# A change to a kernel

A Trainium2 kernel in raw Bass. Each change is traced through the code before it is run; then its result is given, and at the end why.

## The inputs

From the reference program:

~~~python
D_MODEL = 1024
BATCH = 1
SEQ = 256
DEPTH = 2
N_MIXERS = 2
HEAD_DIM = 64
N_HEADS = D_MODEL // HEAD_DIM
N_RWKV = (DEPTH + 1) // 2
N_MOBA = DEPTH // 2
DECAY_LORA = max(32, int(round(1.8 * D_MODEL ** 0.5 / 32)) * 32)
AAA_LORA = max(32, int(round(1.8 * D_MODEL ** 0.5 / 32)) * 32)
GATE_LORA = max(32, int(round(0.6 * D_MODEL ** 0.8 / 32)) * 32)
GN_EPS = HEAD_DIM * 1e-5
MOBA_BLOCK = 256
MOBA_TOPK = 3
Q_CHUNK = 128
ROPE_THETA = 10000.0
D_FF = -(-8 * D_MODEL // (3 * 256)) * 256
ALPHA = (2 * DEPTH) ** 0.25
BETA = (8 * DEPTH) ** -0.25
LN_EPS = 1e-5
DEPTH_2 = 1
N_MEM = 256
D_MIX = D_MODEL
ML_HEADS = 4
ML_DH = D_MIX // 2 // ML_HEADS
ML_W = ML_HEADS * ML_DH
ML_CHUNK = 64
CONV_W = 4
FX_HEADS = 8
FX_DH = (D_MIX - ML_W) // FX_HEADS
FX_W = FX_HEADS * FX_DH
Q_BLOCK = 128
X_HEADS = 4
X_DH = D_MODEL // X_HEADS
D_FF_2 = 4 * D_MODEL
EPS = 1e-6
IN_SIZES = (2 * ML_W, ML_W, ML_W, ML_HEADS, ML_HEADS, FX_W, FX_W, FX_W, FX_HEADS)
def setup_inputs(seed=0):
    out = dict(first_inputs(seed))
    for name, value in second_inputs(seed + 1).items():
        if name != "x":
            out[name + "_2"] = value
    return out
def setup_inputs(seed=0):
    import zlib
    import numpy as np
    out = dict(_drawn_inputs(seed))
    spreads = {}
    factors = {'rwkv_w1': 7.351,
     'rwkv_w2': 7.217,
     'rwkv_a0': 5.047,
     'rwkv_k_k': 7.266,
     'rwkv_k_a': 4.284,
     'rwkv_gn_g': 4.895,
     'rwkv_gn_b': 7.794,
     'ml_conv_b_2': 8.0,
     'ml_b_i_2': 64.0,
     'ml_b_f_2': 31.176,
     'fx_b_f_2': 26.648,
     'ln_x_2': 5.053,
     'ln_mem_2': 3.577}
    for name, (base, spread) in spreads.items():
        noise = np.random.default_rng([zlib.crc32(name.encode()), seed]).standard_normal(out[name].shape)
        drawn = base * np.exp(spread * noise) if base else spread * noise
        out[name] = __import__('jax').numpy.asarray(drawn.astype(out[name].dtype))
    for name, factor in factors.items():
        out[name] = (out[name] * factor).astype(out[name].dtype)
    return out
~~~

## The kernel

This version passes the check below. Parts that the changes do not touch are left out, as marked.

~~~python
from contextlib import ExitStack
import numpy as np
import concourse.bass as bass
from concourse import mybir
F32 = mybir.dt.float32
F32R = mybir.dt.float32r
ALU = mybir.AluOpType
ACT = mybir.ActivationFunctionType
AX_X = mybir.AxisListType.X
P = 128
T = 256
TT = T // P
C = 1024
KT = C // P
HD = 64
# ... lines 16 to 18 left out
WS = 3
ALPHA = (2 * 2) ** 0.25
# ... lines 21 to 56 left out
def weight_plan():
    plan, start = [], {}
    def section(name, slabs):
# ... lines 60 to 100 left out
PCOL = {}
for _name, _n in PARAMS:
    PCOL[_name] = sum(n for _, n in PARAMS[:len(PCOL)])
N_PARAMS = sum(n for _, n in PARAMS)
# ... lines 105 to 110 left out
    at, out = 0, {}
# ... lines 112 to 116 left out
def over(ap, n):
    return ap.unsqueeze(1).broadcast_to([ap.shape[0], n, ap.shape[1]])
def along(ap, n):
    return ap.unsqueeze(2).broadcast_to([ap.shape[0], ap.shape[1], n])
# ... lines 121 to 123 left out
def build(nc, d, out, upto=99):
    plan, first = weight_plan()
    n_slabs = len(plan)
    with ExitStack() as ctx:
        def sb(name, shape, dt=F32, where=None):
            return (where or ctx).enter_context(nc.sbuf_tensor(name, shape, dt))
        def sem(name):
            return ctx.enter_context(nc.semaphore(name))
        ps = ctx.enter_context(nc.psum_tensor("ps", [P, 8, 512], F32))
# ... lines 133 to 135 left out
        x_tm = sb("x_tm", [P, TT, C])
# ... lines 137 to 140 left out
        par = sb("par", [P, N_PARAMS])
        stats = sb("stats", [P, TT, 2, 6])
        mv = sb("mv", [P, TT, 2])
        sd = sb("sd", [P, TT])
        rstd = sb("rstd", [P, TT])
        shift = sb("shift", [P, TT])
        square = sb("square", [P, 4])
        eps_c = sb("eps_c", [P, 3])
# ... lines 149 to 151 left out
        ident = base_c[:, 0:P]
# ... lines 153 to 212 left out
        a_m = ctx.enter_context(ExitStack())
        x_hi = sb("x_hi", [P, KT, T], F32R, a_m)
        x_lo = sb("x_lo", [P, KT, T], F32R, a_m)
        xn = sb("xn", [P, TT, C], where=a_m)
        x_fm = sb("x_fm", [P, KT, T], where=a_m)
        gain = sb("gain", [P, 2, C], where=a_m)
# ... lines 219 to 224 stand in the diff
        gate_bi = sb("gate_bi", [36, 1], where=a_m)
        gate_hi, gate_lo = (mix_lo[:, n:n + 2, :].rearrange("p a b -> p (a b)")[:, 0:36 * KT].rearrange("p (k n) -> p k n", k=KT)
                            for n in (4, 6))
        gi_s, gst_s = mix_hi[:, 6, :], mix_hi[:, 7, :]
# ... lines 229 to 241 left out
        with ExitStack() as a:
            conv_out = sb("conv_out", [P, KT, T], where=a)
            ml_v = sb("ml_v", [P, TT, 512], where=a)
            ml_o = sb("ml_o", [P, TT, 512], where=a)
            fx_q = sb("fx_q", [P, 4, T], where=a)
            fx_k = sb("fx_k", [P, 4, T], where=a)
            fx_v = sb("fx_v", [P, TT, 512], where=a)
            se_s = sb("se_s", [P, 4, 3 * P], where=a)
            se_p = sb("se_p", [P, 4, 3 * P], where=a)
            bias = sb("bias", [P, 4, 3 * P], where=a)
            zf, za, ones_t, gi = (sb(n, [12, T], where=a) for n in ("zf", "za", "ones_t", "gi"))
            gst = sb("gst", [HD, T], where=a)
            tc = sb("tc", [P, TT, HD], where=a)
            em = sb("em", [P, 8], where=a)
# ... lines 256 to 261 stand in the diff
            xq_fm = sb("xq_fm", [P, KT, T], where=a)
            cr_s = sb("cr_s", [P, 4, 512], where=a)
            cr_p = sb("cr_p", [P, 4, 512], where=a)
# ... lines 265 to 267 left out
        hi_done, lo_done, slab_done = sem("hi_done"), sem("lo_done"), sem("slab_done")
        dve_step, act_step, pool_step = sem("dve_step"), sem("act_step"), sem("pool_step")
# ... lines 270 to 352 left out
        stat_ready, sd_ready, xn_ready, tr_ready, xfm_ready, xhi_ready, xlo_ready, xtm_ready = (
            sem(n) for n in ("stat_ready", "sd_ready", "xn_ready", "tr_ready", "xfm_ready", "xhi_ready",
                             "xlo_ready", "xtm_ready"))
        gain_loaded = sem("gain_loaded")
        ffn_act, ffn_taken, hid_hi_done, hid_ready = (
            sem(n) for n in ("ffn_act", "ffn_taken", "hid_hi_done", "hid_ready"))
        p_taken = sem("p_taken")
# ... lines 360 to 367 left out
            sem(n) for n in ("conv_ready", "silu_ready", "gate_mm", "gate_abs", "gate_ln", "gate_rows", "gate_tr",
                             "gate_cols", "em_ready"))
        row_ready, row_taken, w_ready, ml_var, ml_sd, ml_ready, ml_tr, ml_fm = (
# ... lines 371 to 376 stand in the diff
            ("mix0", ("ln_mix_g", 0), ("ln_mix_b", 0), 0, True), ("ffn0", ("ln_ffn_g", 0), ("ln_ffn_b", 0), 0, True),
            ("mix1", ("ln_mix_g", KT), ("ln_mix_b", KT), 0, True), ("ffn1", ("ln_ffn_g", KT), ("ln_ffn_b", KT), 0, True),
            ("ln1", ("ln1_2", 0), None, 2, False), ("mem", ("ln_mem_2", 0), None, 2, False),
# ... lines 380 to 386 stand in the diff
        def k_order(q):
            return [(k, KT * FM_NORMS.index(q) + n) for k, n in (PARTS_ORDER if q in BY_PARTS else IN_ORDER)]
        def feature_bank(q, k):
            return (6, 7, 0, 1)[k // 2] if q in (0, 2, 7) else 4 + k // 2
        def feature_tile(q, k):
            return ps[:, feature_bank(q, k), T * (k % 2):T * (k % 2) + T]
# ... lines 393 to 399 left out
        P_FIRST = {"qkv": 0, "ml_qk": 12, "ml_v": 16, "ml_o": 18, "fx_qk": 20, "fx_v": 24, "x_k": 26, "x_v": 30, "x_q": 34}
# ... lines 401 to 417 left out
            def link(ins):
                count[0] += 1
                ins.then_inc(s, 1)
                eng.wait_ge(s, count[0])
# ... lines 422 to 424 left out
        def _(sp):
            def load_g(g):
# ... lines 427 to 432 left out
                for dst, src in ((gn_g, d["gn_g"]), (gn_b, d["gn_b"])):
                    sp.dma_start(dst[:, :], src[:, at].partition_broadcast(P)).then_inc(gn_loaded, 16)
# ... lines 435 to 469 left out
        def _(act):
# ... lines 471 to 483 left out
            def take_proj(i):
# ... lines 485 to 489 left out
                else:
                    dst = (r_fm, k_fm)[n]
# ... lines 492 to 498 left out
            def scale(q, ks=slice(0, KT)):
                if q in (2, 3):
                    act.wait_ge(mix_hi_done, q)
                    act.wait_ge(mix_lo_done, q)
                elif q in (4, 5):
                    act.wait_ge(lora1_mm, 1)
                for k in range(ks.start, ks.stop):
                    at = KT * MIXES[q][1] + k
                    nc.scalar.activation(mixed[:, q % 2, k, :], xt[:, k, :], ACT.Copy,
                                         scale=less_mu[:, at:at + 1]).then_inc(scaled_ready, 1)
# ... lines 509 to 559 left out
            def key_scale(g):
# ... lines 561 to 564 left out
                for m in range(2):
                    ins = nc.scalar.activation(kmod[:, 2 * m:2 * m + 2, :], av[:, 4 * g + 2 * m:4 * g + 2 * m + 2, :], ACT.Identity,
                                               scale=pcol("rwkv_k_a", 2 * g + m),
                                               bias=one_less_ka[:, 2 * g + m:2 * g + m + 1])
# ... lines 569 to 579 left out
            def decay(g):
                for m in range(2):
                    ins = nc.scalar.activation(mid_step[:, m:m + 1], mid_plus[:, 2 * m + 1:2 * m + 2], ACT.Identity, scale=-1.0,
                                               bias=mid_plus[:, 2 * m:2 * m + 1])
                link(ins)
                nc.scalar.activation(first_decay[:, :], mid_plus[:, :], ACT.Exp)
                for m in range(2):
                    nc.scalar.activation(sdec[:, g, m:m + 1], cum[:, 2 * m, P - 1:P], ACT.Exp, scale=-DECAY,
                                         bias=mid_step[:, m:m + 1])
# ... lines 589 to 745 left out
            def after(i, r=0, per=0):
                hi(i + WS, r, per)
            def deviation(q, t):
                e = NORMS[q][3]
                act.wait_ge(stat_ready, STATS_BEFORE[q] + t + 1)
                nc.scalar.activation(sd[:, t:t + 1], mv[:, t, 1:2], ACT.Sqrt, bias=eps_c[:, e:e + 1]).then_inc(sd_ready, 1)
            def squares_of_all(q, t, src):
                e = NORMS[q][3]
                link(nc.scalar.activation(xn[:, t, :], src[:, t, :], ACT.Square, accum_out=square[:, t:t + 1]))
                nc.scalar.activation(sd[:, t:t + 1], square[:, t:t + 1], ACT.Sqrt, scale=1.0 / C,
                                     bias=eps_c[:, e:e + 1]).then_inc(sd_ready, 1)
            def squares_of_half(q, n):
                e = NORMS[q][3]
                act.wait_ge(stat_ready, STATS_BEFORE[q] + n + 2)
                at = slice(512 * n, 512 * n + 512)
                link(nc.scalar.activation(xn[:, 1, at], x_tm[:, 1, at], ACT.Square, accum_out=square[:, 1 + n:2 + n]))
                if n:
                    nc.scalar.activation(sd[:, 1:2], square[:, 2:3], ACT.Sqrt, scale=1.0 / C,
                                         bias=square[:, 3:4]).then_inc(sd_ready, 1)
                else:
                    link(nc.scalar.activation(square[:, 3:4], square[:, 1:2], ACT.Identity, scale=1.0 / C,
                                              bias=eps_c[:, e:e + 1]))
            def normalized(q, t, src):
                act.wait_ge(rstd_ready, 2 * q + t + 1)
                at = slice(512, C) if t else slice(0, C)
                if NORMS[q][4]:
                    ins = nc.scalar.activation(xn[:, t, at], src[:, t, at], ACT.Identity, scale=rstd[:, t:t + 1],
                                               bias=shift[:, t:t + 1])
                else:
                    ins = nc.scalar.activation(xn[:, t, at], src[:, t, at], ACT.Copy, scale=rstd[:, t:t + 1])
                ins.then_inc(xn_act if t else xn0_ready, 1)
            def to_features(q, k):
                name, g_at, b_at, e, mean = NORMS[q]
# ... lines 779 to 784 stand in the diff
                return nc.scalar.activation(x_fm[:, k, :], feature_tile(q, k), ACT.Copy, scale=pcol(g_at[0], g_at[1] + k))
            def high_part(k, n):
                nc.scalar.copy(x_hi[:, k:k + n, :], x_fm[:, k:k + n, :]).then_inc(xhi_ready, n)
            def features(q):
                if q not in BY_PARTS:
                    for k in range(KT):
                        to_features(q, k).then_inc(xhi_ready, 1)
                    return
                for k in range(2):
                    link(to_features(q, k))
                    high_part(k, 1)
                act.wait_ge(xfm_ready, 2 * FM_NORMS.index(q) + 1)
                high_part(2, 2)
                to_features(q, 6)
                link(to_features(q, 7))
                high_part(6, 2)
                act.wait_ge(xfm_ready, 2 * FM_NORMS.index(q) + 2)
                high_part(4, 2)
            def late_squares(q):
                e, n = NORMS[q][3], FM_NORMS.index(q)
                for t in range(TT):
                    act.wait_ge(xn_act if t else xn0_ready, n + 1)
                    link(nc.scalar.activation(xn[:, t, :], x_tm[:, t, :], ACT.Square, accum_out=square[:, t:t + 1]))
                    nc.scalar.activation(sd[:, t:t + 1], square[:, t:t + 1], ACT.Identity if q == 7 else ACT.Sqrt,
                                         scale=1.0 / C, bias=eps_c[:, e:e + 1]).then_inc(sd_ready, 1)
            def norm(q, second=None):
                if NORMS[q][4]:
                    for t in range(TT):
                        deviation(q, t)
# ... lines 814 to 819 stand in the diff
                    for n in range(2):
                        squares_of_half(q, n)
                    return
                features(q)
# ... lines 824 to 839 stand in the diff
                else:
                    act.wait_ge(slab_done, first["rkv"] + 12)
                    act.wait_ge(y_ready, 5)
                for n, s in enumerate(("g", "b")):
                    nc.scalar.dma_start(gain[:, n, :], d[f"{which}_{s}"][layer:layer + 1, :].partition_broadcast(P))\
                        .then_inc(gain_loaded, 16)
            def ffn(name):
                s0, n, h0, per, rounds = FFN[name]
                slabs = per * (2 if name == "ff2" else 3)
                def step(j, r=0):
                    up, down = ffn_slabs(name, j)
                    if j < n:
                        act.wait_ge(slab_done, up[0] + 1 + r * slabs)
# ... lines 853 to 861 left out
                        if j >= 2:
                            act.wait_ge(slab_done, ffn_slabs(name, j - 1)[1] + 1 + r * slabs)
# ... lines 864 to 877 left out
            def take(n, i, dst, scale=1.0):
                act.wait_ge(slab_done, i + 1)
                nc.scalar.activation(dst, ps[:, n % 3, :].rearrange("p (a b) -> p a b", a=2), ACT.Copy,
                                     scale=scale).then_inc(p_taken, 1)
                after(i)
            def exps(u, s, tiles):
                act.wait_ge(masked_ready, u + 1 - (4 if u >= U_ML else 0))
                for t, c0, c1 in tiles:
                    ins = nc.scalar.activation(s[:, u % 4, c0:c1], s[:, u % 4, c0:c1], ACT.Exp,
                                               scale=rstd[:, t:t + 1] if u >= U_X else 1.0, bias=mx[:, 2 * (u % 4) + t:2 * (u % 4) + t + 1],
                                               accum_out=sm[:, 2 * (u % 4) + t:2 * (u % 4) + t + 1])
# ... lines 889 to 903 left out
            nc.scalar.dma_start(gate_bf[:, :], d["gate_b"][0:12]).then_inc(late_loaded, 16)
            nc.scalar.dma_start(gate_bi[32:36, :], d["gate_b"][12:16]).then_inc(late_loaded, 16)
# ... lines 906 to 935 left out
            norm(2, first["moba_o"] + 2 + WS)
            load_gain("mix", 1, 2)
            act.wait_ge(late_loaded, 64)
            act.wait_ge(slab_done, first["moba_o"] + 4)
            nc.scalar.copy(gate_hi[:, :, 0:12], gate_w[:, :, 0:12])
            nc.scalar.copy(gate_hi[:, :, 32:36], gate_w[:, :, 12:16]).then_inc(gate_w_hi, 1)
# ... lines 942 to 988 stand in the diff
                z = ps[:, MEMORY_BANK[n], :].rearrange("p (a b) -> p a b", a=2)
                dst = gain[:, :, 256 * j:256 * j + 256] if n >= 4 else xk_fm[:, 2 * j:2 * j + 2, 0:T]
                nc.scalar.copy(dst, z).then_inc(p_taken, 1)
# ... lines 992 to 994 left out
            for u in range(4):
                act.wait_ge(row_taken, u + 1)
                nc.scalar.activation(bias[:, u, :], bias[:, u, :], ACT.Exp).then_inc(w_ready, 1)
# ... lines 998 to 1006 left out
            nc.scalar.activation(ml_rs[:, :], ml_rs[:, :], ACT.Sqrt, scale=1.0 / P, bias=eps_c[:, 2:3]).then_inc(ml_sd, 1)
# ... lines 1008 to 1060 left out
        def _(pool):
# ... lines 1062 to 1114 left out
            def gain_offset(q, t, n):
                at = slice(512 * n, 512 * n + 512)
                plink(nc.gpsimd.tensor_tensor(x_tm[:, t, at], xn[:, t, at], gain[:, 0, at], ALU.mult))
                ins = nc.gpsimd.tensor_tensor(x_tm[:, t, at], x_tm[:, t, at], gain[:, 1, at], ALU.add)
                if n:
                    ins.then_inc(xtm_ready, 1)
            for q in range(3):
                pool.wait_ge(xlo_ready, KT * FM_NORMS.index(q) + KT)
                pool.wait_ge(gain_loaded, 32 * (q + 1))
                for t in range(TT):
                    for n in range(2):
                        if q == 1:
                            pool.wait_ge(o_ready, t + 1)
# ... lines 1128 to 1133 stand in the diff
            V = nc.vector
            for n, e in enumerate((LN_EPS, GN_EPS, RMS_EPS)):
                ins = V.memset(eps_c[:, n:n + 1], e)
            link(ins)
            def lo(i, r=0, per=0):
# ... lines 1139 to 1147 left out
                V.tensor_tensor(w_lo[:, i % WS, :], w_raw[:, i % RAW, :], w_hi[:, i % WS, :].bitcast(F32),
                                ALU.subtract).then_inc(lo_done, 1)
# ... lines 1150 to 1156 left out
            def mix_low(n, q, dst, high, k=slice(0, KT)):
                dve.wait_ge(mix_hi_done, n + 1 + (k.stop == KT))
                V.tensor_tensor(dst[:, k, :], mixed[:, q % 2, k, :], high[:, k, :].bitcast(F32),
                                ALU.subtract).then_inc(mix_lo_done, 1)
# ... lines 1161 to 1354 left out
            def after(i, r=0, per=0):
                lo(i + WS, r, per)
            def add_product(src, scale, t, n, last_slab, product, base=0):
                if t and n:
                    dve.wait_ge(slab_done, last_slab + 1)
                else:
                    dve.wait_ge(bank_done, 3 * (product - 1) + 2 * t + n + 1)
                at = src[:, t, 512 * n:512 * n + 512]
                if product == 7:
                    return V.scalar_tensor_tensor(at, ps[:, base + 2 * t + n, :], rstd[:, t:t + 1], at, ALU.mult, ALU.add)
                return V.scalar_tensor_tensor(at, at, scale, ps[:, base + 2 * t + n, :], ALU.mult, ALU.add)
            def half_statistics(t, n):
                return V.bn_stats(stats[:, t, n, :], x_tm[:, t, 512 * n:512 * n + 512])
            def mean_variance(t):
                V.bn_aggr(mv[:, t, :], stats[:, t, :, :].rearrange("p a b -> p (a b)")).then_inc(stat_ready, 1)
# ... lines 1370 to 1376 stand in the diff
                ins.then_inc(rstd_ready, 1)
            def normalized(q, t, at, src):
                dve.wait_ge(rstd_ready, 2 * q + t + 1)
                if NORMS[q][4]:
                    ins = V.tensor_scalar(xn[:, t, at], src[:, t, at], mv[:, t, 0:1], rstd[:, t:t + 1],
                                          ALU.subtract, ALU.mult)
                else:
                    ins = V.tensor_scalar(xn[:, t, at], src[:, t, at], rstd[:, t:t + 1], None, ALU.mult)
                ins.then_inc(xn_dve if t else xn0_ready, 1)
# ... lines 1386 to 1391 stand in the diff
                return V.tensor_scalar(x_fm[:, k, :], feature_tile(q, k), pcol(g_at[0], g_at[1] + k), None, ALU.mult)
            def low_part(q, k, n, ready):
                dve.wait_ge(xhi_ready, KT * FM_NORMS.index(q) + ready)
                V.tensor_tensor(x_lo[:, k:k + n, :], x_fm[:, k:k + n, :], x_hi[:, k:k + n, :].bitcast(F32), ALU.subtract)\
                 .then_inc(xlo_ready, n)
            def features(q, ks=range(KT)):
                if q not in BY_PARTS:
                    g_at = NORMS[q][1]
                    for k in ks:
                        dve.wait_ge(xhi_ready, KT * FM_NORMS.index(q) + 2 * (k // 2) + 2)
                        V.scalar_tensor_tensor(x_lo[:, k, :], feature_tile(q, k), pcol(g_at[0], g_at[1] + k),
                                               x_hi[:, k, :].bitcast(F32), ALU.mult, ALU.subtract).then_inc(xlo_ready, 1)
                    return
                to_features(q, 2)
                low_part(q, 0, 1, 1)
                to_features(q, 3).then_inc(xfm_ready, 1)
                low_part(q, 1, 1, 2)
                low_part(q, 2, 2, 4)
                to_features(q, 4)
                to_features(q, 5).then_inc(xfm_ready, 1)
                low_part(q, 6, 2, 6)
                low_part(q, 4, 2, 8)
            def first_half_sums(scale, last_slab, product, base=0):
                add_product(x_tm, scale, 0, 0, last_slab, product, base)
                link(add_product(x_tm, scale, 0, 1, last_slab, product, base))
                half_statistics(0, 0)
                link(half_statistics(0, 1))
                mean_variance(0)
                link(add_product(x_tm, scale, 1, 0, last_slab, product, base))
                half_statistics(1, 0)
            def norm(q, scale, last_slab, product):
                base = 0 if q else 2
                first_half_sums(scale, last_slab, product, base)
                scales(q, 0)
                link(add_product(x_tm, scale, 1, 1, last_slab, product, base))
                link(half_statistics(1, 1))
# ... lines 1428 to 1434 stand in the diff
                    return V.tensor_tensor(w_lo[:, second % WS, at], w_raw[:, second % RAW, at],
                                           w_hi[:, second % WS, at].bitcast(F32), ALU.subtract)
                add_product(x_tm, 1.0, 0, 0, last_slab, product)
                add_product(x_tm, 1.0, 0, 1, last_slab, product).then_inc(xn0_ready, 1)
                add_product(x_tm, 1.0, 1, 0, last_slab, product).then_inc(xn_dve, 1)
                dve.wait_ge(half_hi, q - 5)
                lo_half(0)
                features(q, range(2))
                add_product(x_tm, 1.0, 1, 1, last_slab, product).then_inc(xn_act, 1)
# ... lines 1444 to 1474 stand in the diff
                    V.scalar_tensor_tensor(xn[:, t, at], x_tm[:, t, at], rstd[:, t:t + 1], gain[:, 0, at],
                                           ALU.mult, ALU.mult).then_inc(final_ready, 1)
                add_product(x_tm, 1.0, 0, 0, last_slab, product)
                add_product(x_tm, 1.0, 0, 1, last_slab, product).then_inc(stat_ready, 1)
                add_product(x_tm, 1.0, 1, 0, last_slab, product).then_inc(stat_ready, 1)
                scales(8, 0)
                dve.wait_ge(gain_loaded, 16 * 9)
                result(0, slice(0, C))
                add_product(x_tm, 1.0, 1, 1, last_slab, product).then_inc(stat_ready, 1)
# ... lines 1484 to 1486 left out
            def ffn(name):
                s0, n, h0, per, rounds = FFN[name]
                slabs = per * (2 if name == "ff2" else 3)
                def step(j, r=0):
                    up, down = ffn_slabs(name, j)
                    if j < n:
# ... lines 1493 to 1496 left out
                        dve.wait_ge(slab_done, up[-1] + 1 + r * slabs)
# ... lines 1498 to 1510 left out
                        V.tensor_tensor(hid_lo[:, j % 2, :], hid[:, j % 2, :], hid_hi[:, j % 2, :].bitcast(F32),
                                        ALU.subtract).then_inc(hid_ready, 1)
# ... lines 1513 to 1524 left out
            def masked(u, s, tiles, mask):
                dve.wait_ge(scores_ready, u + 1)
                for t, c0, c1 in tiles:
                    n = 2 * (u % 4) + t
                    ins = V.tensor_tensor_reduce(out=s[:, u % 4, c0:c1], in0=ps[:, 4 + u % 4, c0:c1], in1=mask(u, t, c0, c1),
                                                 scale=1.0, scalar=-3.0e38, op0=ALU.add, op1=ALU.max,
                                                 accum_out=rs[:, n:n + 1])
# ... lines 1532 to 1557 left out
            dve.wait_ge(xtm_ready, 2)
# ... lines 1559 to 1563 left out
            def rope(g, n):
                src, dst, rt, c = ((ma_q, ma_q2, rt_q, HD ** -0.5), (ma_k, ma_k2, rt_k, 1.0))[n]
                if g:
                    dve.wait_ge(rope_done, 2 * g + n - 1)
                dve.wait_ge(p_taken, 3 * g + n + 1)
# ... lines 1569 to 1572 left out
                V.tensor_tensor(dst[:, :, :], dst[:, :, :], rt[:, :, :], ALU.add).then_inc(rope_done, 1)
# ... lines 1574 to 1594 left out
                    for i in range(2):
                        after(first["moba_o"] + i)
                out_low(O_MOBA + g, ma_o, slice(2 * g, 2 * g + 2))
            dve.wait_ge(xtm_ready, 4)
# ... lines 1599 to 1604 stand in the diff
            V.tensor_tensor(gate_lo[:, :, 32:36], gate_w[:, :, 12:16], gate_hi[:, :, 32:36].bitcast(F32), ALU.subtract)\
# ... lines 1606 to 1621 stand in the diff
            link(V.tensor_tensor(zf[:, :], zf[:, :], za[:, :], ALU.subtract))
# ... lines 1623 to 1639 stand in the diff
            link(ins)
            for n in range(1, 4):
                if n == 2:
                    for j in range(2):
                        after(first["ml_v"] + j)
# ... lines 1645 to 1658 left out
            def rows(u, n):
                dve.wait_ge(row_ready, n + 1)
                for t, c0, c1 in CAUSAL:
                    z = ps[:, 3, 0:c1 - c0]
                    dst = bias[:, u, c0:c1]
# ... lines 1664 to 1670 left out
            for j in range(4):
                rows(j, j)
                after(first["fx_qk"] + j)
                if j == 1:
                    dve.wait_ge(silu_ready, 1)
                    V.tensor_scalar(conv_out[:, 4:8, :], conv_out[:, 4:8, :], P ** -0.5, None, ALU.mult).then_inc(silu_ready, 1)
# ... lines 1677 to 1688 left out
            for u in range(4):
                dve.wait_ge(scores_ready, U_ML + u + 1)
                dve.wait_ge(w_ready, u + 1)
                for t, c0, c1 in CAUSAL:
                    ins = V.tensor_tensor_reduce(out=se_s[:, u, c0:c1], in0=ps[:, 4 + u, c0:c1], in1=bias[:, u, c0:c1],
                                                 scale=1.0, scalar=0.0, op0=ALU.mult, op1=ALU.add,
                                                 accum_out=den[:, 4 * t + u:4 * t + u + 1])
# ... lines 1696 to 1779 left out
        def _(pe):
# ... lines 1781 to 2139 left out
            def transposes(q, waits=((0, 0), (0, 0), (0, 0))):
                for t in range(TT):
                    warm(ps[:, waits[t][0], :], waits[t][1])
                    transposed(q, t, range(KT))
                warm(ps[:, waits[2][0], :], waits[2][1])
# ... lines 2145 to 2238 left out
            for g in range(3):
# ... lines 2240 to 2245 left out
                else:
                    pe.wait_ge(o_lo_done, O_MOBA + 1)
                    pe.wait_ge(p_taken, 12)
# ... lines 2249 to 2270 left out
            moba_unit(3, 0, 0)
            moba_unit(3, 0, 1)
            moba_unit(2, 1, 1)
            moba_unit(3, 1, 0)
# ... lines 2275 to 2282 stand in the diff
                for k in range(KT):
                    last = three(ps[0:36, 3, 0:T], gate_hi[:, k, :], gate_lo[:, k, :], x_hi[:, k, :], x_lo[:, k, :],
                                 k == 0, k == KT - 1)
                last.then_inc(gate_mm, 1)
# ... lines 2287 to 2291 left out
            def memory_product(n):
                pe.wait_ge(p_taken, MEMORY_TAKEN[n])
# ... lines 2294 to 2306 left out
            for name, n, kind in (("ml_qk", 4, wide_fm), ("ml_v", 2, wide_tm), ("ml_o", 2, wide_tm),
                                  ("fx_qk", 4, wide_fm), ("fx_v", 2, wide_tm)):
                for j in range(n):
# ... lines 2310 to 2315 stand in the diff
                    transposes(5)
                    gate_columns()
            def fx_scores(g):
# ... lines 2319 to 2341 left out
            def ml_transposes():
                pe.wait_ge(ml_ready, 1)
                for b in range(2):
                    for m in range(2):
                        for t in range(TT):
                            last = nc.tensor.transpose(ps[:, b, T * m + P * t:T * m + P * t + P],
# ... lines 2348 to 2353 stand in the diff
                last.then_inc(scores_ready, 1)
            memory_product(0)
            memory_product(1)
            for u in range(4):
                p_transposes(U_ML + u, se_s, "causal")
# ... lines 2359 to 2361 left out
            pe.wait_ge(p_taken, P_FIRST["x_k"] + 2)
# ... lines 2363 to 2379 left out
            pe.wait_ge(p_taken, P_FIRST["x_k"] + 5)
# ... lines 2381 to 2397 left out
            pe.wait_ge(p_taken, P_FIRST["x_q"])
# ... lines 2399 to 2458 left out
def lay_out(inputs):
# ... lines 2460 to 2470 left out
    features = lambda w: np.ascontiguousarray(w.reshape(-1, P, w.shape[-1]).transpose(1, 0, 2))
# ... lines 2472 to 2490 left out
    for which, names in CONST_SETS.items():
# ... lines 2492 to 2504 left out
~~~

## The check

Each version is built for the chip and then run in the instruction-level simulator with its race detector on. The run must end, and the outputs must be finite and agree with the reference within bounds. A version can fail by a data race, a semaphore race, a deadlock, NaN or inf, wrong values, a read of memory that it has not written, or a refusal by the build. The simulator fills memory that was never written with NaN and refuses most reads of bytes that still belong to an earlier tile.

## Change 1, to the kernel above

~~~diff
--- before.py
+++ after.py
@@ -219,6 +219,7 @@
         xk_fm = sb("xk_fm", [P, KT, T + 3], where=a_m)
         conv_in = xk_fm
         gsel = sb("gsel", [P, 12, P], F32R, a_m)
+        ln1_gain, ln1_offset = (sb(n, [P, KT], where=a_m) for n in ("ln1_gain", "ln1_offset"))
         sel = sb("sel", [P, 12], where=a_m)
         gate_w = sb("gate_w", [P, KT, 16], where=a_m)
         gate_bf = sb("gate_bf", [12, 1], where=a_m)
@@ -256,6 +257,11 @@
             den = sb("den", [P, 8], where=a)
             ml_rs = sb("ml_rs", [P, 8], where=a)
             se_o = sb("se_o", [P, 2, T], where=a)
+            factor_col, factor_dev = (sb(n, [P, TT], where=a) for n in ("factor_col", "factor_dev"))
+            factor_wide = se_s[:, 0, 0:T].rearrange("p (t c) -> p t c", t=TT)
+            factor_row = se_s[:, 1, 0:T]
+            mem_tm = conv_out[:, :, :].rearrange("p (t a) c -> p t (a c)", t=TT)
+            ml_z = fx_q[0:36, 0, :]
             ml_y = x_fm[:, 0:4, :].rearrange("p a (b c) -> p (a b) c", c=P)
             ml_sq = x_fm[:, 4:8, :].rearrange("p a (b c) -> p (a b) c", c=P)
         with ExitStack() as a:
@@ -371,6 +377,8 @@
             sem(n) for n in ("row_ready", "row_taken", "w_ready", "ml_var", "ml_sd", "ml_ready", "ml_tr", "ml_fm"))
         bank_done = sem("bank_done")
         rstd_ready, xn0_ready, xn_act, xn_dve = sem("rstd_ready"), sem("xn0_ready"), sem("xn_act"), sem("xn_dve")
+        factor_spread, factor_tr, factor_set, factored = (
+            sem(n) for n in ("factor_spread", "factor_tr", "factor_set", "factored"))
         zero_set, half_hi = sem("zero_set"), sem("half_hi")
         mem_loaded, final_ready = sem("mem_loaded"), sem("final_ready")
         NORMS = [
@@ -380,7 +388,7 @@
             ("lnx", ("ln_x_2", 0), None, 2, False), ("ln2", ("ln2_2", 0), None, 2, False),
             ("final", None, None, 2, False)]
         FM_NORMS = [0, 1, 2, 4, 5, 6, 7]
-        STATS_BEFORE = {0: 0, 1: 2, 2: 4, 3: 6, 4: 8, 8: 11}
+        STATS_BEFORE = {0: 0, 1: 2, 2: 4, 3: 6, 8: 8}
         BY_PARTS = (0, 1, 2, 4)
         PARTS_ORDER = [(0, 1), (1, 2), (2, 4), (3, 4), (6, 6), (7, 6), (4, 8), (5, 8)]
         IN_ORDER = [(k, k + 1) for k in range(KT)]
@@ -779,6 +787,9 @@
                 act.wait_ge(tr_ready, KT * FM_NORMS.index(q) + 2 * (k // 2) + 2)
                 if q not in BY_PARTS and q != 5:
                     return nc.scalar.activation(x_hi[:, k, :], feature_tile(q, k), ACT.Copy, scale=pcol(g_at[0], g_at[1] + k))
+                if q == 4:
+                    return nc.scalar.activation(x_fm[:, k, :], feature_tile(q, k), ACT.Identity,
+                                                scale=ln1_gain[:, k:k + 1], bias=ln1_offset[:, k:k + 1])
                 if b_at:
                     return nc.scalar.activation(x_fm[:, k, :], feature_tile(q, k), ACT.Identity,
                                                 scale=pcol(g_at[0], g_at[1] + k), bias=pcol(b_at[0], b_at[1] + k))
@@ -814,6 +825,7 @@
                         normalized(q, t, x_tm)
                         if t == 0:
                             hi_half(second, 0)
+                    q = 4 if q == 3 else q
                 else:
                     act.wait_ge(stat_ready, STATS_BEFORE[q] + 1)
                     squares_of_all(q, 0, x_tm)
@@ -824,16 +836,13 @@
                 if second:
                     hi_half(second, 1)
                     after(second - WS + 1)
-            def last_of_first_model():
+            def squares_of_residual():
+                junk = x_fm[:, :, :].rearrange("p (t a) c -> p t (a c)", t=TT)
                 for t in range(TT):
-                    deviation(3, t)
-                act.wait_ge(stat_ready, STATS_BEFORE[4] + 1)
-                squares_of_all(4, 0, x_tm)
-                squares_of_half(4, 0)
-                normalized(4, 0, x_tm)
-                squares_of_half(4, 1)
-                normalized(4, 1, x_tm)
-                features(4)
+                    act.wait_ge(xtm_ready, 7 + t)
+                    link(nc.scalar.activation(junk[:, t], x_tm[:, t, :], ACT.Square, accum_out=square[:, t:t + 1]))
+                    nc.scalar.activation(factor_dev[:, t:t + 1], square[:, t:t + 1], ACT.Sqrt, scale=1.0 / C,
+                                         bias=eps_c[:, 2:3]).then_inc(sd_ready, 1)
             def load_gain(which, layer, q):
                 if q:
                     act.wait_ge(xtm_ready, 2 * q)
@@ -942,47 +951,53 @@
             act.wait_ge(sel_set, 1)
             nc.scalar.copy(gsel[:, :, :], along(sel[:, :], P)).then_inc(gsel_set, 1)
             ffn("ffn1")
-            last_of_first_model()
-            for i in (31, 32):
-                after(first["ffn1"] + i)
-            nc.scalar.dma_start(gain[:, :, :], d["mem"]).then_inc(mem_loaded, 16)
+            norm(3, first["ffn1"] + 31 + WS)
+            nc.scalar.dma_start(mem_tm, d["mem"]).then_inc(mem_loaded, 16)
+            def takes(section, n, dst, scale=lambda j: 1.0, js=None):
+                for j in js or range(n):
+                    take(P_FIRST[section] + j, first[section] + j, dst(j), scale(j))
+            def take_scaled(name, j, dst, func=ACT.Copy):
+                n = P_FIRST[name] + j
+                act.wait_ge(slab_done, first[name] + j + 1)
+                for t in range(TT):
+                    ins = nc.scalar.activation(dst[:, t, 256 * j:256 * j + 256], ps[:, n % 3, T * t:T * t + T], func,
+                                               scale=factor_col[:, t:t + 1])
+                ins.then_inc(p_taken, 1)
+                after(first[name] + j)
+            conv_part = lambda j: conv_in[:, 2 * j:2 * j + 2, 3:T + 3]
+            takes("ml_qk", 4, conv_part, js=(0, 1))
+            squares_of_residual()
+            act.wait_ge(mem_loaded, 16)
+            for t in range(TT):
+                squares_of_all(5, t, mem_tm)
+            takes("ml_qk", 4, conv_part, js=(2,))
+            normalized(5, 1, mem_tm)
             act.wait_ge(gate_abs, 1)
             link(nc.scalar.activation(za[:, :], za[:, :], ACT.Exp, scale=-1.0))
             nc.scalar.activation(za[:, :], za[:, :], ACT.Ln, bias=1.0).then_inc(gate_ln, 1)
-            def takes(section, n, dst, scale=lambda j: 1.0):
-                for j in range(n):
-                    take(P_FIRST[section] + j, first[section] + j, dst(j), scale(j))
-            takes("ml_qk", 4, lambda j: conv_in[:, 2 * j:2 * j + 2, 3:T + 3])
+            takes("ml_qk", 4, conv_part, js=(3,))
             act.wait_ge(gate_rows, 1)
             nc.scalar.activation(gst_s[0:12], gst[0:12, :], ACT.Copy, scale=-1.0)
             nc.scalar.copy(gi_s[0:4], gi[0:4, :]).then_inc(row_hi, 1)
-            act.wait_ge(mem_loaded, 16)
-            for t in range(TT):
-                squares_of_all(5, t, gain)
-            normalized(5, 1, gain)
-            takes("ml_v", 2, lambda j: ml_v[:, :, 256 * j:256 * j + 256])
+            for j in range(2):
+                take_scaled("ml_v", j, ml_v)
             for k in (0, 1, 6, 7):
                 ins = to_features(5, k)
             link(ins)
             act.wait_ge(gate_tr, 1)
             nc.scalar.copy(tc[:, :, :], ps[:, 3, 0:P].rearrange("p (a b) -> p a b", a=2)).then_inc(gate_cols, 1)
             for j in range(2):
-                act.wait_ge(slab_done, first["ml_o"] + j + 1)
-                n = P_FIRST["ml_o"] + j
-                nc.scalar.activation(ml_o[:, :, 256 * j:256 * j + 256], ps[:, n % 3, :].rearrange("p (a b) -> p a b", a=2),
-                                     ACT.Sigmoid).then_inc(p_taken, 1)
-                after(first["ml_o"] + j)
+                take_scaled("ml_o", j, ml_o, ACT.Sigmoid)
             act.wait_ge(conv_ready, 1)
             nc.scalar.activation(conv_out[:, :, :], conv_out[:, :, :], ACT.Silu).then_inc(silu_ready, 1)
             takes("fx_qk", 4, lambda j: (fx_q, fx_k)[j // 2][:, 2 * (j % 2):2 * (j % 2) + 2, :],
                   lambda j: (HD ** -0.5, 1.0)[j // 2])
-            dst = lambda j: fx_v[:, :, 256 * j:256 * j + 256]
-            take(P_FIRST["fx_v"], first["fx_v"], dst(0))
+            take_scaled("fx_v", 0, fx_v)
             act.wait_ge(slab_done, first["fx_v"] + 2)
             act.wait_ge(xfm_ready, 2 * FM_NORMS.index(5) + 2)
             for i in range(4):
                 high_part(2 * i, 2)
-            take(P_FIRST["fx_v"] + 1, first["fx_v"] + 1, dst(1))
+            take_scaled("fx_v", 1, fx_v)
             def take_memory(n):
                 j = n % 4
                 act.wait_ge(slab_done, memory_slab(n) + 1)
@@ -1128,6 +1143,20 @@
                         else:
                             pool.wait_ge(hid_ready, (0, 0, 11)[q] + 2 * t + n + 1)
                         gain_offset(q, t, n)
+            pool.wait_ge(xlo_ready, KT * FM_NORMS.index(4) + KT)
+            pool.wait_ge(gain_loaded, 128)
+            for t in range(TT):
+                for n in range(2):
+                    gain_offset(3, t, n)
+            pool.wait_ge(factor_set, 1)
+            for name, n in (("ml_qk", 4), ("fx_qk", 4)):
+                for j in range(n):
+                    pool.wait_ge(p_taken, P_FIRST[name] + j + 1)
+                    if name == "ml_qk":
+                        part = conv_in[:, 2 * j:2 * j + 2, 3:T + 3]
+                    else:
+                        part = (fx_q, fx_k)[j // 2][:, 2 * (j % 2):2 * (j % 2) + 2, :]
+                    nc.gpsimd.tensor_tensor(part, part, over(factor_row, 2), ALU.mult).then_inc(factored, 1)
         @block.vector
         def _(dve):
             link = chain(dve, dve_step)
@@ -1370,7 +1399,7 @@
             def scales(q, t):
                 dve.wait_ge(sd_ready, 2 * q + t + 1)
                 ins = V.reciprocal(rstd[:, t:t + 1], sd[:, t:t + 1])
-                if NORMS[q][4] and q != 3:
+                if NORMS[q][4]:
                     link(ins)
                     ins = V.scalar_tensor_tensor(shift[:, t:t + 1], mv[:, t, 0:1], -1.0, rstd[:, t:t + 1],
                                                  ALU.mult, ALU.mult)
@@ -1386,6 +1415,9 @@
             def to_features(q, k):
                 name, g_at, b_at, e, mean = NORMS[q]
                 dve.wait_ge(tr_ready, KT * FM_NORMS.index(q) + 2 * (k // 2) + 2)
+                if q == 4:
+                    return V.tensor_scalar(x_fm[:, k, :], feature_tile(q, k), ln1_gain[:, k:k + 1], ln1_offset[:, k:k + 1],
+                                           ALU.mult, ALU.add)
                 if b_at:
                     return V.tensor_scalar(x_fm[:, k, :], feature_tile(q, k), pcol(g_at[0], g_at[1] + k),
                                            pcol(b_at[0], b_at[1] + k), ALU.mult, ALU.add)
@@ -1428,7 +1460,7 @@
                 mean_variance(1)
                 scales(q, 1)
                 normalized(q, 1, slice(0, 512), x_tm)
-                features(q)
+                features(4 if q == 3 else q)
             def sums_and_features(q, last_slab, product, second):
                 def lo_half(n):
                     at = slice(SLAB // 2 * n, SLAB // 2 * n + SLAB // 2)
@@ -1444,31 +1476,6 @@
                 features(q, range(2, KT))
                 dve.wait_ge(hi_done, second + 1)
                 lo_half(1).then_inc(lo_done, 1)
-            def last_of_first_model(scale, last_slab, product):
-                def centred(t, at):
-                    return V.scalar_tensor_tensor(x_tm[:, t, at], x_tm[:, t, at], mv[:, t, 0:1], gain[:, 0, at],
-                                                  ALU.subtract, ALU.mult)
-                def scaled(t, at):
-                    dve.wait_ge(rstd_ready, 6 + t + 1)
-                    V.scalar_tensor_tensor(x_tm[:, t, at], x_tm[:, t, at], rstd[:, t:t + 1], gain[:, 1, at],
-                                           ALU.mult, ALU.add).then_inc(stat_ready, 1)
-                first_half_sums(scale, last_slab, product)
-                dve.wait_ge(gain_loaded, 128)
-                link(centred(0, slice(0, C)))
-                scales(3, 0)
-                link(add_product(x_tm, scale, 1, 1, last_slab, product))
-                link(half_statistics(1, 1))
-                mean_variance(1)
-                scaled(0, slice(0, C))
-                scales(3, 1)
-                link(centred(1, slice(0, 512)))
-                scaled(1, slice(0, 512))
-                link(centred(1, slice(512, C)))
-                scaled(1, slice(512, C))
-                scales(4, 0)
-                scales(4, 1)
-                normalized(4, 1, slice(0, 512), x_tm)
-                features(4)
             def last_norm(last_slab, product):
                 def result(t, at):
                     dve.wait_ge(rstd_ready, 17 + t)
@@ -1599,6 +1606,9 @@
             norm(2, ALPHA, first["moba_o"] + 3, 3)
             for i in (2, 3):
                 after(first["moba_o"] + i)
+            for dst, name in ((ln1_gain, "ln_ffn_g"), (ln1_offset, "ln_ffn_b")):
+                V.tensor_tensor(dst[:, :], par[:, PCOL[name] + KT:PCOL[name] + 2 * KT], par[:, PCOL["ln1_2"]:PCOL["ln1_2"] + KT],
+                                ALU.mult)
             V.tensor_tensor(sel[:, :], ident[:, 0:12], ident[:, 32:RS], ALU.add).then_inc(sel_set, 1)
             dve.wait_ge(gate_w_hi, 1)
             V.tensor_tensor(gate_lo[:, :, 0:12], gate_w[:, :, 0:12], gate_hi[:, :, 0:12].bitcast(F32), ALU.subtract)
@@ -1606,16 +1616,33 @@
              .then_inc(gate_w_lo, 1)
             ffn("ffn1")
             dve.wait_ge(xtm_ready, 6)
-            last_of_first_model(ALPHA, first["ffn1"] + 32, 4)
+            norm(3, ALPHA, first["ffn1"] + 32, 4)
             for i in (31, 32):
                 after(first["ffn1"] + i)
             V.memset(conv_in[:, :, 0:3], 0.0)
             V.memset(ones_t[:, :], 1.0)
             link(V.memset(gst[:, :], 0.0))
             dve.wait_ge(late_loaded, 64)
+            for j in range(2):
+                after(first["ml_qk"] + j)
+            for t in range(TT):
+                dve.wait_ge(sd_ready, 8 + t + 1)
+                ins = V.reciprocal(factor_col[:, t:t + 1], factor_dev[:, t:t + 1])
+                ins.then_inc(rstd_ready, 1)
+            dve.wait_ge(rstd_ready, 10)
+            V.tensor_scalar(factor_wide, along(factor_col[:, :], P), 1.0, None, ALU.mult).then_inc(factor_spread, 1)
+            dve.wait_ge(mem_loaded, 16)
+            scales(5, 0)
+            normalized(5, 0, slice(0, C), mem_tm)
+            scales(5, 1)
+            normalized(5, 1, slice(0, 512), mem_tm)
+            dve.wait_ge(factor_tr, 1)
+            link(V.tensor_scalar(factor_row, ps[:, 5, 0:T], 1.0, None, ALU.mult))
             dve.wait_ge(gate_mm, 1)
-            link(V.tensor_scalar(zf[:, :], ps[0:12, 3, 0:T], gate_bf[:, :], None, ALU.add))
-            link(V.tensor_scalar(gi[0:4, :], ps[32:36, 3, 0:T], gate_bi[32:36, :], None, ALU.add))
+            V.tensor_tensor(ml_z, ps[0:36, 3, 0:T], factor_row[0:36], ALU.mult).then_inc(factor_set, 1)
+            dve.wait_ge(factor_set, 1)
+            link(V.tensor_scalar(zf[:, :], ml_z[0:12], gate_bf[:, :], None, ALU.add))
+            link(V.tensor_scalar(gi[0:4, :], ml_z[32:36], gate_bi[32:36, :], None, ALU.add))
             V.scalar_tensor_tensor(za[:, :], zf[:, :], -1.0, zf[:, :], ALU.mult, ALU.max).then_inc(gate_abs, 1)
             dve.wait_ge(gate_ln, 1)
             link(V.tensor_scalar(zf[:, :], zf[:, :], 0.0, None, ALU.min))
@@ -1623,17 +1650,13 @@
             link(V.tensor_tensor_scan(gst[0:12, :], ones_t[:, :], zf[:, :], 0.0, ALU.mult, ALU.add))
             link(V.tensor_tensor(gi[0:4, :], gi[0:4, :], gst[0:4, :], ALU.subtract))
             V.tensor_tensor_scan(gst[32:36, :], ones_t[0:4, :], gi[0:4, :], 0.0, ALU.mult, ALU.max).then_inc(gate_rows, 1)
-            for j in range(4):
+            for j in range(2, 4):
                 after(first["ml_qk"] + j)
-            dve.wait_ge(mem_loaded, 16)
-            scales(5, 0)
-            normalized(5, 0, slice(0, C), gain)
-            scales(5, 1)
-            normalized(5, 1, slice(0, 512), gain)
             dve.wait_ge(row_hi, 1)
             V.scalar_tensor_tensor(gst_s[32:RS], gst[0:12, :], -1.0, gst_s[0:12].bitcast(F32), ALU.mult, ALU.subtract)
             V.tensor_tensor(gi_s[32:36], gi[0:4, :], gi_s[0:4].bitcast(F32), ALU.subtract).then_inc(row_lo, 1)
-            dve.wait_ge(p_taken, P_FIRST["ml_qk"] + 4)
+            dve.wait_ge(factored, 4)
+            dve.wait_ge(xn_act, FM_NORMS.index(5) + 1)
             for k in range(KT):
                 ins = V.tensor_scalar(conv_out[:, k, :], conv_in[:, k, 0:T], pcol("ml_conv_w_2", k), pcol("ml_conv_b_2", k),
                                       ALU.mult, ALU.add)
@@ -2275,8 +2298,7 @@
             moba_unit(3, 1, 1)
             transposes(2, ((5, 7), (5, 4), (5, 2)))
             ffn("ffn1", 2)
-            pe.wait_ge(stat_ready, STATS_BEFORE[3] + 1)
-            transposes(4, ((1, 30), (0, 0), (0, 0)))
+            transposes(4, ((0, 0), (1, 7), (1, 4)))
             def gates():
                 pe.wait_ge(xlo_ready, KT * FM_NORMS.index(4) + KT)
                 pe.wait_ge(gate_w_lo, 1)
@@ -2310,6 +2332,11 @@
                     project(P_FIRST[name] + j, first[name] + j, kind, k_order(4) if name == "ml_qk" and j == 0 else None)
                     if name == "ml_qk" and j == 0:
                         gates()
+                    if name == "ml_qk" and j == 2:
+                        pe.wait_ge(factor_spread, 1)
+                        for t in range(TT):
+                            last = nc.tensor.transpose(ps[:, 5, P * t:P * t + P], factor_wide[:, t, :], ident)
+                        last.then_inc(factor_tr, 1)
                     if name == "fx_qk":
                         row(j)
                 if name == "ml_v":
@@ -2348,6 +2375,7 @@
                                                        ml_y[:, 4 * t + 2 * b + m, :], ident)
                     last.then_inc(ml_tr, 1)
             pe.wait_ge(silu_ready, 2)
+            pe.wait_ge(factored, 8)
             for u in range(4):
                 for t, c0, c1 in CAUSAL:
                     last = mm(ps[:, 4 + u, c0:c1], conv_out[:, u, tok(t)], conv_out[:, 4 + u, 0:c1 - c0], start=True, stop=True)
~~~

### Trace

1. Hunks in order.
   - Tiles `ln1_gain`, `ln1_offset` [128,8]; `factor_col`, `factor_dev` [128,2]. Views: `factor_wide` = `se_s[:,0]`, `factor_row` = `se_s[:,1]`, `mem_tm` = all of `conv_out`, `ml_z` = `fx_q[0:36,0]`.
   - Four semaphores; `STATS_BEFORE` loses 4 and has 8:8.
   - ACT and DVE `to_features` use the new columns for q=4. ACT `norm` maps 3 to features 4; `squares_of_residual` replaces `last_of_first_model`.
   - ACT stream: memory goes into `mem_tm`; `take_scaled` for `ml_v`, `ml_o`, `fx_v`.
   - Pool: `gain_offset(3,...)`, then eight in-place products with `factor_row`.
   - DVE: `scales` gives `shift` for q=3; gate inputs pass through `ml_z`; memory normalization moves earlier; conv gets new waits.
   - PE: `transposes(4)` without the stat wait, factor transposes into bank 5, wait `factored` 8.

2. Algebra. LayerNorm 3 leaves xn; x = xn·g + b; ln1 then gives x·l/rms. `ln1_gain` = g·l and `ln1_offset` = b·l, from columns `KT:2*KT` of the parameters, which match norm 3's ("ln_ffn_g", KT). So features 4 lack only the per-token 1/rms. Every projection is linear, so the factor may come later: `ml_qk` before the conv (Pool), `ml_v`, `ml_o`, `fx_v` by per-partition scale (Sigmoid's scale acts before the function), `fx_qk` by Pool, gates before their bias. All six consumers are covered.

3. Counters. `stat_ready`: norm 3 makes two increments (7, 8) through `mean_variance`, so 8:8 fits the last norm. `sd_ready`: `deviation(3)` gives 7, 8; the residual 9, 10; `squares_of_all(5)` 11, 12. `rstd_ready`: `scales(3)` 7, 8; the reciprocals of `factor_dev` 9, 10; `scales(5)` 11, 12. `xn0_ready` and `xn_act`: norm 3 now makes the increments that q=4 made. `xtm_ready`: 6 from the loop, then 7 and 8, matching `act.wait_ge(xtm_ready, 7 + t)`. All agree.

4. Are the new gain columns written before ACT reads them? DVE writes them, then `.then_inc(sel_set, 1)` follows on the same queue; ACT has `act.wait_ge(sel_set, 1)` before `ffn("ffn1")`. The Trainium skill's PSUM page calls VectorE's queue strict FIFO. DVE's own read comes after waits on ACT's `sd_ready` 7, after that chain. Closed.

5. Norm 3 on PE: is dropping the stat wait safe? Feature banks for q=4 are 4 to 7; `add_product` with base 0 reads banks 0 to 3. The first warm has count 0; `warm` on bank 1 with 7 comes after tile 0's transposes, which need ACT's `xn0_ready`, itself after `scales(3,0)`, after the linked bank-1 product. Bank 1 is free. The body of `transposed` is left out; its `FM_NORMS` count is unchanged.

6. Can Pool overwrite x_tm or read xn early? `pool.wait_ge(xlo_ready, KT * FM_NORMS.index(4) + KT)` needs all low parts, hence all transposes and both halves of xn. `gain_loaded` 128 equals four loads of 32. ACT's junk goes into `x_fm` only after `xtm_ready` 7, behind the same `xlo_ready`, so DVE's reads of `x_fm` are over. ACT then overwrites xn for memory only after `xtm_ready` 8, when Pool has read xn and gain. Pool's first-half add is followed by a `plink` wait and the counted add, as in the retained helper. Closed.

7. `mem_tm`: does the DMA hit live bytes? ACT issues it after `norm(3)`; `normalized(3,1)` waited for `rstd_ready` 8, after DVE's wait on the last ffn1 slab, so ffn1 matmuls are over. Its last readers are DVE `normalized(5,1)` and ACT `normalized(5,1)`. The conv writes `conv_out` after `dve.wait_ge(xn_act, FM_NORMS.index(5) + 1)`, that is 5: norms 0, 1, 2, 3 and memory. Closed.

8. Factor row. `factor_wide` [128,2,128] repeats a token's factor along the free axis; transposing gives `ps[:,5,128t+c]` = factor of token 128t+c on every partition. The DVE copy is linked; `ml_z` takes one PSUM and one SBUF input, both from partition 0, which is legal. Rows 32:36 then use `gate_bi[32:36]`, the same quadrant.

9. Does bank 5 get overwritten early? `transposes(5)` writes banks 4 to 7, and DVE releases memory xn before it reads bank 5, so xn counts do not protect it. PE runs `transposes(5)` after `ml_v` j=1. That slab is `ml_qk`+5 if the sections are consecutive (the plan is left out). Its low part comes from `lo(i + WS)` at `after(first["ml_qk"] + 2)`, now in `for j in range(2, 4)`, after `gate_rows` and so after the bank-5 read. `project`'s body is left out, but a three-product projection needs that low part. Closed on this chain.

10. Deadlock? DVE's early `after` for j=0,1 needs slabs `ml_qk` 0 and 1 done and highs from ACT's early takes; neither needs factors. DVE then needs `sd_ready` 10: ACT, after Pool. PE finishes j=2, then waits `factor_spread`, which needs nothing from j=2. ACT take j=2 needs only that slab. `normalized(5,1)` needs `rstd_ready` 12, from DVE before `factor_tr`. ACT waits `gate_abs`; DVE supplies it after `factor_tr` and `gate_mm`, both already reachable. PE j=3 needs slab +3, low part made by `after` j=0. Then `gate_ln`, `gate_rows`, take 3, `after` 2 and 3. No cycle. ACT's two highs in `norm(3, ffn1+34)` are slabs +34 and +35, as `after(31)` and `after(32)` gave; `hi_half`'s body is left out.

11. Pool products: `p_taken` 13 to 16, then 21 to 24; shapes [128,2,256] against `over(factor_row, 2)`. No PSUM operand. Does the conv read unscaled parts? `dve.wait_ge(factored, 4)` prevents it. Is `ml_z` overwritten early by `fx_q`? ACT takes `fx_qk` after `gate_abs`, after both reads. Is `se_s` rewritten while Pool reads `factor_row`? ML scores come after `pe.wait_ge(factored, 8)`, and DVE's `se_s` writes wait for those scores. That wait protects `fx_q` and `fx_k` as well, if `fx_scores` is called after it; those calls are left out.

12. ACT's `factor_col` reads follow `rstd_ready` 12, past 10. DVE's `factor_wide` follows its own `rstd_ready` 10. ACT's takes still advance `p_taken` once each, on the second half. Growth is about a hundred bytes per partition.

13. No failing line is found. The riskiest access is bank 5, shared by the factor row and `transposes(5)`; the delayed `after(first["ml_qk"] + 2)` closes it through the second `ml_v` slab. Left-out helpers (`hi_half`, `project`, the FX order) hold the remaining risk. The forecast is a pass.

Verdict before the run: it passes the check (chance of passing: 80 in 100).

### Result

The version passed the check. It also gave the right result on a Trainium2 chip.

## Why change 1 passed

A near version failed with a data race:

~~~text
RaceCondition: Single-core race (core 0)
WRITE(sd) without proper synchronization with prior op READ(sd) which is DVE instruction #730, but this WRITE is only synchronized with DVE instructions through #723.
Prior Instruction I-3453 : DVE Reciprocal wait:S[sd_ready]>=9 out=[dt.float32@factor_col_set:[[2, 128], [1, 1]]] in=[dt.float32@sd_set:[[2, 128], [1, 1]]]  update:S[rstd_ready]++1
Current Instruction I-1385 : ACT Activation wait:S[act_step]>=23 out=[dt.float32@sd_set:[[2, 128], [1, 1]]] in=[dt.float32@square_set:[[4, 128], [1, 1]], dt.float32@eps_c_set+2:[[3, 128], [1, 1]], 0.0009765625, 0] func=ActivationFunctionType.Sqrt  update:S[sd_ready]++1
~~~

From that version to this one:

~~~diff
--- before.py
+++ after.py
@@ -258,5 +258,5 @@
             ml_rs = sb("ml_rs", [P, 8], where=a)
             se_o = sb("se_o", [P, 2, T], where=a)
-            factor_col = sb("factor_col", [P, TT], where=a)
+            factor_col, factor_dev = (sb(n, [P, TT], where=a) for n in ("factor_col", "factor_dev"))
             factor_wide = se_s[:, 0, 0:T].rearrange("p (t c) -> p t c", t=TT)
             factor_row = se_s[:, 1, 0:T]
@@ -842,5 +842,5 @@
                     act.wait_ge(xtm_ready, 7 + t)
                     link(nc.scalar.activation(junk[:, t], x_tm[:, t, :], ACT.Square, accum_out=square[:, t:t + 1]))
-                    nc.scalar.activation(sd[:, t:t + 1], square[:, t:t + 1], ACT.Sqrt, scale=1.0 / C,
+                    nc.scalar.activation(factor_dev[:, t:t + 1], square[:, t:t + 1], ACT.Sqrt, scale=1.0 / C,
                                          bias=eps_c[:, 2:3]).then_inc(sd_ready, 1)
             def load_gain(which, layer, q):
@@ -1628,5 +1628,5 @@
             for t in range(TT):
                 dve.wait_ge(sd_ready, 8 + t + 1)
-                ins = V.reciprocal(factor_col[:, t:t + 1], sd[:, t:t + 1])
+                ins = V.reciprocal(factor_col[:, t:t + 1], factor_dev[:, t:t + 1])
                 ins.then_inc(rstd_ready, 1)
             dve.wait_ge(rstd_ready, 10)
~~~

The riskiest place is the two-column deviation buffer `sd`. ACT runs `squares_of_residual()` and then `squares_of_all(5, t, mem_tm)`. Between them stands only `act.wait_ge(mem_loaded, 16)`, which says nothing of DVE. DVE's `V.reciprocal(factor_col[:, t:t + 1], factor_dev[:, t:t + 1])` may still be pending then.

The line that keeps it right is `factor_col, factor_dev = ...`. The residual's deviation goes to `factor_dev`, so the memory norm's write of `sd` meets no open reader of it. The last earlier readers of `sd` are `scales(3, t)`, and ACT's `normalized(3, 1)` has already waited for `rstd_ready` 8.

The near version kept both deviations in `sd`. Its message names DVE Reciprocal I-3453, `wait:S[sd_ready]>=9`, reading `sd` and writing `factor_col`, against ACT Activation I-1385, which writes `sd` with scale 0.0009765625 (1/1024). That ACT instruction is likely the Sqrt of `squares_of_all(5, 0, mem_tm)`. ACT had waited for `rstd_ready` 8 but for neither 9 nor 10, so nothing ordered write after read.

The deciding rule, from the message: a write needs a synchronization with the earlier read on another engine. The architecture page agrees that engines meet only through semaphores.

The trace in hindsight. The counts of step 3 recheck: `sd_ready` 7 and 8, 9 and 10, 11 and 12, and the same for `rstd_ready`.

The trace missed the deciding place. It lists `factor_dev` in step 1 and counts semaphores in step 3, but never asks who still reads `sd` when the memory norm writes it. Step 13 puts the greatest risk at bank 5, which step 9 closes soundly through `after(first["ml_qk"] + 2)`.

Steps 5, 9, 10 and 11 lean in part on left-out bodies (`transposed`, `project`, `hi_half`, the calls of `fx_scores`). Step 4 rests on FIFO order for the gain writes being done when `sel_set` is raised. The simulator pass settles these for the checker; the chip gave the right result too.

To carry over. When a change adds a second ACT-to-DVE handoff through a small scratch tile such as `sd`, check that ACT has waited for DVE's read before it next writes that tile; a producer semaphore with correct counts does not show it.
